# A change to a kernel

A Trainium2 kernel in raw Bass. Each change is traced through the code before it is run; then its result is given, and at the end why.

## The inputs

From the reference program:

~~~python
D_MODEL = 1024
BATCH = 1
SEQ = 128
DEPTH = 2
DEC_BATCH = 1
DEC_SEQ = 512
PAST_LEN = 128
GRID_W = 64
HEAD_DIM = 64
A_HEADS = 8
A_KV_HEADS = 2
B_HEADS = 8
NA_ROWS = 8
NA_COLS = 16
Q_BLOCK = 128
ROPE_THETA = 10000.0
D_INNER = 2 * D_MODEL
SSD_HEAD_DIM = 64
SSD_HEADS = D_INNER // SSD_HEAD_DIM
SSD_GROUPS = 4
SSD_STATE = 128
SSD_CONV = 5
SSD_CHUNK = 128
D_FF = 2816
N_MOD = 9
N_ATTN_LAYERS = (DEPTH + 1) // 2
N_SSD_LAYERS = DEPTH // 2
EPS = 1e-6
A_Q = A_HEADS * HEAD_DIM
A_KV = A_KV_HEADS * HEAD_DIM
B_W = B_HEADS * HEAD_DIM
ATTN_IN = A_Q + 2 * A_KV + 3 * B_W
ATTN_OUT = A_Q + B_W
SSD_BC = SSD_GROUPS * SSD_STATE
SSD_CONV_DIM = D_INNER + 2 * SSD_BC
SSD_IN = D_INNER + SSD_CONV_DIM + 2 * SSD_HEADS
kernel_name = "hybrid_flow_gqa_natten_ssd_macaron"
~~~

The reference program's inputs, by name, type and shape:

~~~text
x_prompt: float32 [1, 128, 1024]
x_sample: float32 [1, 512, 1024]
cache_attn_k: float32 [1, 1, 128, 2, 64]
cache_attn_v: float32 [1, 1, 128, 2, 64]
cache_na_k: float32 [1, 1, 128, 8, 64]
cache_na_v: float32 [1, 1, 128, 8, 64]
state_ssd_fwd: float32 [1, 1, 32, 64, 128]
state_ssd_bwd: float32 [1, 1, 32, 64, 128]
c: float32 [1, 1024]
c_ctx: float32 [1024]
w_mod: float32 [2, 1024, 9216]
b_mod: float32 [2, 9216]
norm_pre: float32 [2, 3, 1024]
norm_post: float32 [2, 3, 1024]
ffn_w_gate: float32 [2, 2, 1024, 2816]
ffn_w_up: float32 [2, 2, 1024, 2816]
ffn_w_down: float32 [2, 2, 2816, 1024]
attn_w_in: float32 [1, 1024, 2304]
attn_w_out: float32 [1, 1024, 1024]
attn_q_norm: float32 [1, 64]
attn_k_norm: float32 [1, 64]
na_rpb: float32 [1, 8, 15, 31]
ssd_w_in: float32 [1, 1024, 5184]
ssd_conv_w: float32 [1, 5, 3072]
ssd_conv_b: float32 [1, 3072]
ssd_dt_bias: float32 [1, 64]
ssd_a_log: float32 [1, 2, 32]
ssd_d: float32 [1, 32]
ssd_norm: float32 [1, 2048]
ssd_w_out: float32 [1, 2048, 1024]
~~~

## The kernel

This version passes the check below. Parts that the changes do not touch are left out, as marked.

~~~python
import concourse.bass as bass
from concourse import mybir
from contextlib import ExitStack
import numpy as np
F32 = mybir.dt.float32
F32R = mybir.dt.float32r
ACT = mybir.ActivationFunctionType
ALU = mybir.AluOpType
AXX = mybir.AxisListType.X
D = 1024
KD = D // 128
CTX, LAT = 128, 512
T = CTX + LAT
# ... lines 14 to 22 left out
HD = 64
# ... lines 24 to 51 left out
def units_of(phases):
# ... lines 53 to 65 left out
    at, freed, tenant, events = 0, {"dve": 0, "act": 0}, {}, 0
    held = None
    for i, u in enumerate(units):
# ... lines 69 to 73 left out
        u.before = [tenant[b] for b in u.banks if b in tenant]
        for b in u.banks:
            tenant[b] = u
# ... lines 77 to 91 left out
        self.eng, self.sem, self.n = eng, sem, 0
# ... lines 93 to 101 left out
    if j == 0:
        return (0, 1)
    return ((0,) if j < BLK - 1 else ()) if second else (1,)
STATES = [(c, j, g, w) for c, (j, second) in enumerate(CHUNKS) for g in range(GROUPS) for w in state_dirs(j, second)]
class Job:
    def __init__(self, i, kind, t, b):
        self.i, self.kind, self.t, self.b = i, kind, t, b
        na = kind in ("nc", "nl")
        self.tq, self.tk, self.to = (6 + t, 10 + t, 4 + t) if na else (t, 4, t)
        self.n = {"gc": CTX, "nc": CTX, "gl": T, "nl": 2 * WIN + CTX}[kind]
        self.tiles = [(h, j) for h in range(2) for j in range(self.n // 128)]
        self.groups = [self.tiles[q:q + 4] for q in range(0, len(self.tiles), 4)]
WIN = 128
WINDOW = (0, 8, 24, 32)
def attention_jobs():
    kinds = [("gl", t, b) for t in range(4) for b in range(4)] + [("gc", t, 0) for t in range(4)]
# ... lines 118 to 132 stand in the diff
    units = units_of(phases)
    by_name = {(p.name, p.s): p for p in phases}
    last_sub = subs[-1]
    def units_in(p):
        return units[p.u0:p.u1]
    h_event = {(u.p.name[2], u.p.s, u.n // 2, h): u.event
               for u in units if u.p.name in ("guA", "guB") for h in u.hs}
    mod_at, t = {}, FIRST_MODS
    for u in units:
        if not u.place[0] and u.p.name in ("guA", "guB", "dnA"):
            mod_at[u.u] = list(range(t, min(2 * MT, t + (2 if u.p.name == "dnA" and u.p.s == 0 else 1))))
            t += len(mod_at[u.u])
    jobs = attention_jobs()
    z_units = [u for u in units if u.p.name == "sz"]
    ctx = ExitStack()
    with ctx:
        def sb(name, shape, dt=F32):
            return ctx.enter_context(nc.sbuf_tensor(name, shape, dt))
        def sem(name):
            return ctx.enter_context(nc.semaphore(name))
# ... lines 153 to 176 left out
        def at(name, shape, off, dt=F32):
            return nc.alloc_sbuf_tensor_at(name, shape, dt, offset=A0 + off)
# ... lines 179 to 181 left out
        ft = at("ft", [128, KD, T], 61440)
        sg = at("sg", [128, 2, T], 81920)
        ht = at("ht", [128, T], 87040)
        ssq = ht
        first_products = at("first_products", [128, D], 81920)
        sc = (at("sc0", [128, D], 2 * HB), at("sc1", [128, D], 89600))
        cst = sb("cst", [128, 3 * 128])
        gqk = sb("gqk", [128, 2])
        ident, hones, rotm = cst[:, 0:128], cst[:, 128:256], cst[:, 256:384]
        pt = at("pt", [128, 18, T], 0)
        kc = at("kc", [128, 5, 128], 46080)
        vc = at("vc", [128, 5 * 128], 48640)
        trig = at("trig", [128, 2, LAT], 51200)
        vt = at("vt", [128, BLK, 128], 55296)
        vb = at("vb", [128, 512], 57856)
        vn = at("vn", [128, 8, 512], 59904)
# ... lines 198 to 203 stand in the diff
        def at_m(name, shape, off, dt=F32):
            return nc.alloc_sbuf_tensor_at(name, shape, dt, offset=M0 + off)
        xs = at("xs", [128, XT + BCT, T], 0)
        zb = at("zb", [128, 4, T], 51200)
        pad = at("pad", [128, 2, T + 8], 61440)
        cv = at("cv", [128, 2, T + 4], 66624)
        xdt = at("xdt", [128, 2, 512], 61440)
        xw = at("xw", [128, 512], 65536)
        eb = at("eb", [128, 2, 512], 67584)
        cbt = at("cbt", [128, 2, 512], 71680)
        btok = at("btok", [128, 512], 75776)
        so = at("so", [128, 2, 512], 77824)
        tri = at("tri", [128, 4, 128], 81920)
        dtt = at("dtt", [128, BLK, 64], 83968)
        da = at("da", [128, BLK, 64], 85248)
        wdt = at("wdt", [128, 2, BLK, 32], 86528)
# ... lines 220 to 232 left out
        st = sb("st", [128, 4, 4, 2])
        P = ctx.enter_context(nc.psum_tensor("P", [128, 8, 512], F32))
# ... lines 235 to 265 left out
        g_tot = sem("g_tot")
        g_rt = sem("g_rt")
        g_dg = sem("g_dg")
        g_rb = sem("g_rb")
        attn_in = sem("attn_in")
        at_free = sem("at_free")
        tb_in = [sem("tb_in0"), sem("tb_in1")]
        kv_out = sem("kv_out")
        hq_sq = sem("hq_sq")
        hq_sum = sem("hq_sum")
        hq_log = sem("hq_log")
        hq_root = sem("hq_root")
        hq_norm = sem("hq_norm")
        rot_done = sem("rot_done")
        roped = sem("roped")
        va_tr = sem("va_tr")
        v_tr = sem("v_tr")
        v_cp = sem("v_cp")
# ... lines 284 to 293 stand in the diff
        st_in = sem("st_in")
        sb_spill = sem("sb_spill")
        sb_back = [sem("sb_back3"), sem("sb_back4")]
        st_out = [sem("st_out0"), sem("st_out1")]
        z_out = [sem("z_out%d" % i) for i in range(4)]
        z_back = [sem("z_back0"), sem("z_back1"), sem("z_back2")]
        pad_done = sem("pad_done")
        conv_step = sem("conv_step")
        conv_done = sem("conv_done")
        xs_done = sem("xs_done")
        sp_dve = sem("sp_dve")
        sp_act = sem("sp_act")
        dt_tr = sem("dt_tr")
        da_done = sem("da_done")
        dec_sum = sem("dec_sum")
        dec_exp = sem("dec_exp")
# ... lines 310 to 332 left out
        block = ctx.enter_context(nc.Block())
        def two(ap):
            return ap.rearrange("p (b c) -> p b c", b=2)
        def acc(u):
            return P[:, u.banks[0]:u.banks[0] + 2, 0:C] if len(u.hs) == 2 else P[:, u.banks[0], 0:C]
        def tokens(ap, u):
            return two(ap) if len(u.hs) == 2 else half(ap, u.hs[0])
        def half(ap, h):
            return ap[:, C * h:C * h + C]
        def bc_last(ap, n):
            return ap.rearrange("p (a o) -> p a o", o=1).to_broadcast([ap.shape[0], ap.shape[1], n])
        def bc_mid(ap, n):
            return ap.rearrange("p (o b) -> p o b", o=1).to_broadcast([ap.shape[0], n, ap.shape[1]])
        def chunk(j):
            return slice(128 * j, 128 * j + 128)
        def flat(s):
# ... lines 349 to 359 stand in the diff
            return ap.rearrange("p (c r) -> p r c", r=8)
        def queries(ap, job):
            t0 = CTX + 128 * job.b if job.kind in ("gl", "nl") else 0
            return ap[:, t0:t0 + 128]
        PRE, POST = 0, 1
        def norm_no(kind, s):
            return 2 * s + kind
        def norm_bank(kind, s, h):
            return 6 if kind == POST or (s == 0 and h) else 7
        def norm_scale(kind, s, h):
            return P[:, norm_bank(kind, s, h), 0:C]
        def norm_total(kind, s, h):
            return P[:, norm_bank(kind, s, h), C:C + 3]
        ADDED = {PRE: (2, 4, 6), POST: (1, 2, 3, 4, 5, 6)}
        DIRECT = {PRE: (1, 3, 5, 7), POST: (7,)}
# ... lines 375 to 381 left out
        SIDES = (((0, 0, CTX), (1, CTX, C)), ((1, C, T),))
# ... lines 383 to 392 left out
        def _(sp):
# ... lines 394 to 411 left out
            def attention_inputs(p):
                sp.wait_ge(unit_done, p.u0)
                for dst, src in ((gqk[:, :], d["gqk"]), (kc[:, :, :], d["kc"]),
# ... lines 415 to 420 left out
            def ssd_states(p):
# ... lines 422 to 426 left out
                n_ctx = sum(1 for c, *_ in STATES if c < 3)
# ... lines 428 to 440 left out
            mods_due = sorted(mod_at)
# ... lines 442 to 466 left out
        def _(pool):
# ... lines 468 to 480 left out
            def ssd():
# ... lines 482 to 484 left out
                def decay_operand(i):
                    c, j, g = ITEMS[i]
                    for w in range(2):
                        if i:
                            pool.wait_ge(seg_done, 2 * (i - 1) + w + 1)
                        G.tensor_tensor(rb[:, w, :].rearrange("p (h l) -> p h l", h=GH), bc_mid(tri[:, w, :], GH),
                                        bc_last(da[:, j, 32 * w + GH * g:32 * w + GH * g + GH], 128), ALU.mult).then_inc(rb_done, 1)
                def weighted(c, j, g, w):
# ... lines 493 to 495 left out
                    G.tensor_tensor(xw[:, :].rearrange("p (h q) -> p h q", h=GH),
                                    xtok[:, 512 * g:512 * g + 512].rearrange("p (h q) -> p h q", h=GH),
                                    bc_last(wdt[:, w, j, GH * g:GH * g + GH], HD), ALU.mult).then_inc(xw_done, 1)
                for c, (j, second) in enumerate(CHUNKS):
# ... lines 500 to 502 left out
                    for g in range(GROUPS):
                        if second:
# ... lines 505 to 507 left out
                            for w in range(2):
                                if i:
                                    pool.wait_ge(diag_done, i)
                                G.tensor_tensor(xdt[:, w, :].rearrange("p (h q) -> p h q", h=GH),
                                                xtok[:, 512 * g:512 * g + 512].rearrange("p (h q) -> p h q", h=GH),
                                                bc_last(dtt[:, j, 32 * w + GH * g:32 * w + GH * g + GH], HD),
                                                ALU.mult).then_inc(xdt_done, 1)
                        for w in state_dirs(j, second):
                            weighted(c, j, g, w)
            def window(s, place, s_next):
# ... lines 518 to 522 left out
                if where == "L1" and s_next is not None:
                    for k in SQUARES[0].get(i, ()):
# ... lines 525 to 529 left out
            for u in units:
# ... lines 531 to 533 left out
                if u.place[0] == "F0" and s:
                    for k in SQUARES[1].get(u.place[1], ()):
# ... lines 536 to 541 left out
        def _(act):
            def high(u):
# ... lines 544 to 547 left out
                nc.scalar.copy(wh[:, u.u % SPLITS, 0:n], raw[:, u.u % 2, 0:n]).then_inc(hi_done, 1)
# ... lines 549 to 561 left out
            def post_factor(s, k):
                act.wait_ge(fac_ready, 2 * s + 2)
                act.wait_ge(sq_done[0], KD * norm_no(POST, s) + k + 1)
                for c, t0, t1 in SIDES[0]:
                    ins = nc.scalar.activation(ft[:, k, t0:t1], ft[:, k, t0:t1], ACT.Identity, scale=gp[:, k, c:c + 1])
                ins.then_inc(fac_done, 1)
            def root(kind, s, h):
                act.wait_ge(tot_done[h], norm_no(kind, s) + 1)
                act.wait_ge(consts, 1)
                nc.scalar.activation(r3[:, h, 0, :], norm_total(kind, s, h), ACT.Sqrt, bias=eps[:, 0:1], scale=1.0 / D).then_inc(rt_done[h], 1)
# ... lines 572 to 579 left out
            def window0(s, i, last):
# ... lines 581 to 586 left out
                if s < last_sub:
                    for k in SQUARES[0].get(i, ()):
# ... lines 589 to 591 left out
                    for pair in NORMED[0].get(i, ()):
                        for k in (2 * pair, 2 * pair + 1):
                            shifted(s + 1, 0, k)
            def window1(s, i, last):
# ... lines 596 to 598 left out
                for k in SQUARES[1].get(i, ()):
# ... lines 600 to 602 left out
                for pair in NORMED[1].get(i, ()):
                    for k in (2 * pair, 2 * pair + 1):
                        shifted(s, 1, k)
            def head_square(k):
# ... lines 607 to 609 left out
                nc.scalar.square(sqb[:, k % 2, :], pt[:, k, :]).then_inc(hq_sq, 1)
            def head_root(k):
                r = rsb[:, k % 2, :]
                act.wait_ge(hq_sum, k + 1)
                if k >= 2:
                    act.wait_ge(hq_norm, k - 1)
                nc.scalar.activation(two(r), P[:, 6:8, 0:C], ACT.Ln, bias=eps[:, 0:1], scale=1.0 / HD).then_inc(hq_log, 1)
                act.wait_ge(hq_log, k + 1)
                nc.scalar.activation(r, r, ACT.Exp, scale=-0.5).then_inc(hq_root, 1)
            def prepare(i):
                if i == 0:
                    head_square(0)
                if i < 5:
                    head_root(i)
                    if i < 4:
                        head_square(i + 1)
            def load_bias(t):
                act.dma_start(tb[t % 2][:, :], d["bias"][t]).then_inc(tb_in[t % 2], 16)
            def exps(job):
                i, q = job.i, job.i % 4
# ... lines 630 to 636 stand in the diff
            def turn(job):
                i = job.i
                if i >= 2:
                    act.wait_ge(pv_done, i - 1)
# ... lines 641 to 647 stand in the diff
                act.dma_start(d["kv"][:, 0:2, :], pt[:, 4:6, 0:CTX]).then_inc(kv_out, 16)
                act.dma_start(d["kv"][:, 2:10, :], pt[:, 10:18, 0:CTX]).then_inc(kv_out, 16)
                load_bias(0)
                for f in range(4):
                    act.wait_ge(v_tr, f + 1)
                    nc.scalar.copy(vn[:, :, 128 * f:128 * f + 128], flat(f).rearrange("p (b c) -> p b c", b=8)).then_inc(v_cp, 1)
                act.wait_ge(v_tr, 5)
# ... lines 655 to 667 stand in the diff
                A(em[0:64, 0, 0:T], rb[0:64, 0, 0:T], ACT.Exp).then_inc(sp_act, 1)
                act.wait_ge(sp_dve, 2)
                A(rb[0:64, 1, 0:T], em[0:64, 1, 0:T], ACT.Ln).then_inc(sp_act, 1)
                act.wait_ge(ssd_in, 48)
                A(arow, arow, ACT.Exp).then_inc(sp_act, 1)
                act.wait_ge(dec_sum, 1)
                nc.scalar.copy(rt[0:64, :], flat(0)[0:64, 0:T]).then_inc(dec_exp, 1)
                A(wdt[:, :, :, :], P[:, 2, 0:320].rearrange("p (w j h) -> p w j h", w=2, j=BLK), ACT.Exp).then_inc(dec_exp, 1)
                A(cd[:, :, :], P[:, 3, 0:320].rearrange("p (j h) -> p j h", j=BLK), ACT.Exp).then_inc(dec_exp, 1)
                def decays(i):
                    for w in range(2):
                        act.wait_ge(seg_done, 2 * i + w + 1)
                        if i:
                            act.wait_ge(diag_done, i)
                        A(em[:, w, :], P[:, 2 * w:2 * w + 2, :].rearrange("p b c -> p (b c)"), ACT.Exp).then_inc(e_done, 1)
                for c, (j, second) in enumerate(CHUNKS):
                    for k in range(5):
                        act.wait_ge(prep_tr, 5 * c + k + 1)
                        if c:
                            if k < 4:
                                act.wait_ge(xw_done, sum(1 for x in STATES if x[0] < c))
                                act.wait_ge(xdt_done, 2 * sum(1 for x in ITEMS if x[0] < c)) if c > 3 else None
                            else:
                                act.wait_ge(s_sum, sum(1 for x in STATES if x[0] < c))
                        dst = xtok[:, 512 * k:512 * k + 512] if k < 4 else btok[:, :]
                        nc.scalar.copy(dst, P[:, 6 + k % 2, :]).then_inc(prep_cp, 1)
# ... lines 694 to 714 left out
                nc.scalar.activation(r5[:, 0, :], P[:, 7, 256:256 + BLK], ACT.Sqrt, bias=eps[:, 0:1], scale=1.0 / (128 * ZT)).then_inc(g_rt, 1)
                for f in range(ZT):
                    act.wait_ge(y_norm, f + 1)
                    nc.scalar.copy((xh if f < KD else yh)[:, f % KD, :], xs[:, f, :]).then_inc(y_high, 1)
# ... lines 719 to 731 left out
            for u in units:
# ... lines 733 to 755 left out
                elif p.name == "sx":
# ... lines 757 to 759 left out
                    nc.scalar.copy(pad[:, b, 2:2 + CTX], acc(u)[:, 0, 0:CTX])
                    nc.scalar.copy(pad[:, b, CTX + 6:C + 6], acc(u)[:, 0, CTX:C])
                    nc.scalar.copy(pad[:, b, C + 6:T + 6], acc(u)[:, 1, :]).then_inc(pad_done, 1)
# ... lines 763 to 766 left out
                    nc.scalar.activation(xs[:, n, 0:CTX], cv[:, b, 0:CTX], ACT.Silu)
                    nc.scalar.activation(xs[:, n, CTX:T], cv[:, b, CTX + 4:T + 4], ACT.Silu).then_inc(xs_done, 1)
# ... lines 769 to 784 left out
        def _(dve):
# ... lines 786 to 795 left out
            def spread(kind, s, h):
# ... lines 797 to 799 left out
                V.tensor_tensor(dg[:, h, :, :], bc_mid(ident, 3), bc_last(r3[:, h, 1, :], 128), ALU.mult).then_inc(dg_done[h], 1)
            def update(s, h, pair):
                dve.wait_ge(rb_ready[h], norm_no(POST, s) + 1)
                k = 2 * pair
                scale = norm_scale(POST, s, h)
                f2 = ft[:, k:k + 2, C * h:C * h + C]
                if h == 0:
                    dve.wait_ge(fac_done, KD * s + k + 2)
                    me(V.tensor_tensor(f2, f2, bc_mid(scale, 2), ALU.mult))
                else:
                    for j in (k, k + 1):
                        me(V.scalar_tensor_tensor(half(ft[:, j, :], h), half(ft[:, j, :], h), gp[:, j, 1:2], scale,
                                                  ALU.mult, ALU.mult))
# ... lines 813 to 815 left out
            def normed(s, h, k):
                dve.wait_ge(rb_ready[h], norm_no(PRE, s) + 1)
                for c, t0, t1 in SIDES[h]:
                    ins = V.scalar_tensor_tensor(ft[:, k, t0:t1], x[:, k, t0:t1], ga[:, k, c:c + 1],
                                                 norm_scale(PRE, s, h)[:, t0 - C * h:t1 - C * h], ALU.mult, ALU.mult)
# ... lines 821 to 827 left out
            def window0(s, i):
                if i == 0:
                    spread(POST, s, 0)
                for pair in UPDATE[0].get(i, ()):
                    update(s, 0, pair)
                if s < last_sub:
                    if i == PRE_SCALE[0]:
                        spread(PRE, s + 1, 0)
                    for pair in NORMED[0].get(i, ()):
# ... lines 837 to 841 left out
            def window1(s, i):
# ... lines 843 to 846 left out
                for pair in UPDATE[1].get(i, ()):
# ... lines 848 to 850 left out
                for pair in NORMED[1].get(i, ()):
# ... lines 852 to 856 left out
            def mod_tile(t):
# ... lines 858 to 862 left out
                for c in range(2):
                    V.scalar_tensor_tensor(products if c == 0 else w, w, 1.0, sc[c][:, :], ALU.mult, ALU.mult,
                                           accum_out=mod[:, t, c:c + 1]).then_inc(mod_mac, 1)
            def head_norm(k):
                dve.wait_ge(attn_in, 16 * 4)
                dve.wait_ge(hq_root, k + 1)
                V.scalar_tensor_tensor(pt[:, k, :], pt[:, k, :], gqk[:, k // 4:k // 4 + 1], rsb[:, k % 2, :],
                                       ALU.mult, ALU.mult).then_inc(hq_norm, 1)
            def rope(k):
                dve.wait_ge(rot_done, k + 1)
                dve.wait_ge(hq_norm, k + 1)
                V.tensor_tensor(turned[:, :], P[:, 6, :], trig[:, 1, :], ALU.mult).then_inc(at_free, 1)
                me(V.tensor_tensor(pt[:, k, CTX:T], pt[:, k, CTX:T], trig[:, 0, :], ALU.mult))
                me.wait()
                dve.wait_ge(at_free, k + 1)
                V.tensor_tensor(pt[:, k, CTX:T], pt[:, k, CTX:T], turned[:, :], ALU.add).then_inc(roped, 1)
# ... lines 879 to 882 left out
                if i < 5:
                    head_norm(i)
                if i == 6:
                    dve.wait_ge(va_tr, 1)
                    V.tensor_copy(vt[:, :, :], flat(3)[:, 0:T].rearrange("p (b c) -> p b c", b=BLK)).then_inc(at_free, 1)
            def front(job):
                i, q = job.i, job.i % 4
                mx, nm = st[:, 0, q, :], st[:, 1, q, :]
                dve.wait_ge(qk_done, i + 1)
                if job.kind == "nl":
                    w = (0, 1, 1, 2)[job.b]
                    dve.wait_ge(tb_in[job.t % 2], 16 * (job.t // 2 + 1))
                    table = tb[job.t % 2].rearrange("p (h w c) -> p h w c", h=2, w=3)[:, :, w, :]
                    me(V.tensor_tensor(score(job)[:, :, 0:2 * WIN], score(job)[:, :, 0:2 * WIN], table, ALU.add))
                    me.wait()
# ... lines 898 to 931 stand in the diff
                neg, ln = rb[0:64, 0, 0:T], rb[0:64, 1, 0:T]
                dve.wait_ge(freed["dve"], u_dt.freed)
                me(V.tensor_scalar(m, v, 0.0, None, ALU.max))
                me(V.tensor_scalar(neg, v, -1.0, None, ALU.mult))
                me.wait()
                V.tensor_tensor(neg, neg, v, ALU.min).then_inc(sp_dve, 1)
                dve.wait_ge(sp_act, 1)
                V.tensor_scalar(u, e, 1.0, None, ALU.add).then_inc(sp_dve, 1)
                dve.wait_ge(sp_dve, 2)
                me(V.tensor_scalar(neg, u, -1.0, 1e-30, ALU.add, ALU.max))
                me.wait()
                me(V.tensor_scalar(v, neg, 1e-30, None, ALU.is_equal))
                me(V.reciprocal(neg, neg))
                me.wait()
                dve.wait_ge(sp_act, 2)
                me(V.tensor_tensor(neg, neg, ln, ALU.mult))
# ... lines 948 to 950 left out
                me(V.tensor_tensor(neg, neg, e, ALU.mult))
# ... lines 952 to 959 left out
                V.scalar_tensor_tensor(da[:, :, :], dtt[:, :, :], -1.0, bc_mid(arow, BLK), ALU.mult, ALU.mult).then_inc(da_done, 1)
                dve.wait_ge(dec_exp, 3)
                for w in range(2):
                    ins = V.tensor_tensor(wdt[:, w, :, :], wdt[:, w, :, :], dtt[:, :, 32 * w:32 * w + 32], ALU.mult)
                ins.then_inc(wdt_done, 1)
                dve.wait_ge(st_in, 32)
                def take_state(c, j, g, w):
                    n = STATES.index((c, j, g, w))
                    cols = slice(512 * g, 512 * g + 512)
# ... lines 969 to 976 left out
                    decay = bc_last(cd[:, j, 32 * w + GH * g:32 * w + GH * g + GH], HD)
                    if w == 0:
                        src = dst = sf[:, cols]
                    else:
                        src, dst = sbw[:, (4 - j) % 2, cols], sbw[:, (5 - j) % 2, cols]
# ... lines 982 to 985 left out
                    me(V.tensor_tensor(heads(dst), heads(src), decay, ALU.mult))
                    me.wait()
                    V.tensor_tensor(dst, dst, P[:, 7, :], ALU.add).then_inc(s_done, 1)
                for c, (j, second) in enumerate(CHUNKS):
# ... lines 990 to 996 left out
                    for w in range(2):
                        V.tensor_tensor(cbt[:, w, :].rearrange("p (g l) -> p g l", g=GROUPS),
                                        P[:, 7, :].rearrange("p (g l) -> p g l", g=GROUPS),
                                        bc_mid(tri[:, w, :], GROUPS), ALU.mult).then_inc(cbt_done, 1)
                    dve.wait_ge(cbt_done, 2 * (c - 2))
                    for g in range(GROUPS):
                        i = ITEMS.index((c, j, g))
                        for w in range(2):
                            dve.wait_ge(e_done, 2 * i + w + 1)
                            m3 = em[:, w, :].rearrange("p (h l) -> p h l", h=GH)
                            V.tensor_tensor(m3, m3, bc_mid(cbt[:, w, 128 * g:128 * g + 128], GH), ALU.mult).then_inc(m_done, 1)
                        if j:
                            for w in range(2):
                                n = 2 * (i - GROUPS) + w
                                dve.wait_ge(eb_done, n + 1)
                                V.tensor_tensor(eb[:, w, :], eb[:, w, :], P[:, 5, :], ALU.mult).then_inc(offm_done, 1)
# ... lines 1013 to 1016 left out
                        me(V.tensor_tensor(y, y, bc_last(dvec[:, 4 * g:4 * g + 4], 128), ALU.mult))
# ... lines 1018 to 1026 left out
                for f in range(ZT):
                    i = f // 2
                    dve.wait_ge(z_back[i % 3], 16 * (i // 3 + 1))
                    V.tensor_tensor(xs[:, f, :], xs[:, f, :], zin[:, i % 3, f % 2, :], ALU.mult).then_inc(gated, 1)
# ... lines 1031 to 1033 left out
                V.tensor_tensor(rs[:, :].rearrange("p (b c) -> p b c", b=BLK), bc_mid(ident, BLK),
                                bc_last(r5[:, 1, :], 128), ALU.mult).then_inc(g_dg, 1)
                dve.wait_ge(g_rb, 1)
                scale = flat(3)[:, 0:T]
                dve.wait_ge(gated, ZT)
                dve.wait_ge(g_sq, ZT)
                for f in range(ZT + 1):
                    if f < ZT:
                        V.scalar_tensor_tensor(xs[:, f, :], xs[:, f, :], gvec[:, f:f + 1], scale, ALU.mult, ALU.mult).then_inc(y_norm, 1)
# ... lines 1043 to 1056 left out
            def pre_factor(s):
                m0 = SHIFT[s]
                with_bias(m0, 2 * KD)
                V.scalar_tensor_tensor(ga[:, :, :], mod[:, m0 + KD:m0 + 2 * KD, :], 1.0, npre[:, s, :, :],
                                       ALU.add, ALU.mult).then_inc(fac_ready, 1)
            def post_factor(s):
                m0 = SHIFT[s] + 2 * KD
                with_bias(m0, KD)
                V.scalar_tensor_tensor(gp[:, :, :], mod[:, m0:m0 + KD, :], 1.0 if s % 3 == 1 else 0.5, npost[:, s, :, :],
                                       ALU.mult, ALU.mult).then_inc(fac_ready, 1)
# ... lines 1067 to 1076 left out
            for u in units:
# ... lines 1078 to 1102 left out
                if p.name in ("guA", "guB"):
                    if n % 2:
# ... lines 1105 to 1109 left out
                        V.tensor_tensor(t, acc(u), tokens(sg[:, e % 2, :], u), ALU.mult).then_inc(freed["dve"], 2 * len(u.hs))
# ... lines 1111 to 1114 left out
                elif p.name == "ain":
                    if n < 6:
                        ins = V.tensor_copy(tokens(pt[:, n, :], u), acc(u))
                    else:
                        factor = HD ** -0.5 if n < 10 else 1.0
                        turned_grid = grid_columns(pt[:, n, CTX:T])
                        if u.hs[0] == 0:
                            V.tensor_scalar(pt[:, n, 0:CTX], P[:, u.banks[0], 0:CTX], factor, None, ALU.mult)
                            ins = V.tensor_scalar(turned_grid[:, 0:3, :], grid(P[:, u.banks[0], CTX:C]), factor, None, ALU.mult)
                        if u.hs[-1] == 1:
                            ins = V.tensor_scalar(turned_grid[:, 3:8, :], grid(P[:, u.banks[-1], 0:C]), factor, None, ALU.mult)
# ... lines 1126 to 1130 left out
                elif p.name == "sx":
# ... lines 1132 to 1134 left out
                    for k in range(5):
                        src = pad[:, b, k:k + T + 4]
                        if k == 0:
                            V.tensor_scalar(cv[:, b, :], src, w[:, 0:1], w[:, 5:6], ALU.mult, ALU.add).then_inc(freed["dve"], 2)
                            dve.wait_ge(freed["dve"], u.freed)
                        else:
                            ins = V.scalar_tensor_tensor(cv[:, b, :], src, w[:, k:k + 1], cv[:, b, :], ALU.mult, ALU.add)
# ... lines 1142 to 1148 left out
                for t in mod_at.get(u.u, ()):
# ... lines 1150 to 1157 left out
        def _(pe):
# ... lines 1159 to 1165 left out
            def total(kind, s, h, k):
                first = k == DIRECT[kind][0]
                if k == KD - 1:
                    pe.wait_ge(ssq_add[h], added_before(kind, s) + len(ADDED[kind]))
                    sq_total(kind, s, h, 0, first, False)
# ... lines 1171 to 1173 left out
                else:
                    sq_total(kind, s, h, k, first, False).then_inc(sq_sum[h], 1)
            def spread(kind, s, h):
                scale = norm_scale(kind, s, h)
                pe.wait_ge(dg_done[h], norm_no(kind, s) + 1)
                nc.tensor.matmul(scale[:, 0:256], ones[:, :], dg[:, h, 0:2, :].rearrange("p b c -> p (b c)"), start=True, stop=True)
                nc.tensor.matmul(scale[:, 256:C], ones[:, :], dg[:, h, 2, 64:128], start=True, stop=True).then_inc(rb_ready[h], 1)
# ... lines 1181 to 1199 left out
            def unit(u):
                p, s = u.p, u.p.s
                rh, rl = {"dnA": (hh, hl), "dnB": (hh, hl), "soutB": (yh, yl)}.get(p.name, (xh, xl))
                for v in u.before:
                    pe.wait_ge(freed[v.p.freer], v.freed)
                pe.wait_ge(lo_done, u.u + 1)
                for k in range(p.nk):
# ... lines 1207 to 1211 left out
                    if p.name == "aout" and u.n == 0:
                        pe.wait_ge(o_done, 1 + max(job.i for job in jobs if job.to == k))
                    if p.name == "soutA" and u.n == 0:
                        pe.wait_ge(y_split, k + 1)
                    if p.name == "soutB" and u.n == 0:
                        pe.wait_ge(y_split, KD + k + 1)
                    for tenth in range(10):
                        if min(p.nk - 1, tenth * p.nk // 10) == k:
                            if p.name == "ain" and not u.place[0]:
                                prepare(u.n - AHEAD, tenth, s)
                            if u.place[0] == "L1":
                                window0(s, (u.place[1], tenth))
                            if u.place[0] == "F0" and s:
                                window1(s, (u.place[1], tenth))
                    for w, m in ((wh, rh), (wh, rl), (wl, rh)):
                        for i, h in enumerate(u.hs):
                            ins = nc.tensor.matmul(P[:, u.banks[i], 0:C], w[:, u.u % SPLITS, k * 128:(k + 1) * 128],
                                                   m[:, k, C * h:C * h + C],
# ... lines 1230 to 1277 stand in the diff
                        if job.kind == "gc":
                            v = vt[:, 0, cols]
                        elif job.kind == "nc":
                            v = vb[:, own]
                        elif j == m - 1:
                            v = vc[:, cache]
# ... lines 1284 to 1292 stand in the diff
                for f in range(4):
                    for b in range(4):
                        for r in range(2):
                            k0 = CTX + 8 * WINDOW[b] + WIN * r
                            c = 128 * (2 * b + r)
                            ins = nc.tensor.transpose(flat(f)[:, c:c + 128], pt[:, 14 + f, k0:k0 + WIN], ident)
                    ins.then_inc(v_tr, 1)
                pe.wait_ge(v_cp, 3)
                for f in range(4):
# ... lines 1302 to 1316 stand in the diff
                    nc.tensor.matmul(P[:, 6, :], rotm, pt[:, i - 1, CTX:T], start=True, stop=True).then_inc(rot_done, 1)
                if tenth == 5 and i < 5:
                    if i:
                        pe.wait_ge(at_free, i)
                    else:
                        pe.wait_ge(xn_ready[1], KD * (s + 1))
                    pe.wait_ge(hq_sq, i + 1)
                    for b in range(2):
                        ins = nc.tensor.matmul(P[:, 6 + b, 0:C], hones, sqb[:, i % 2, b * C:(b + 1) * C], start=True, stop=True)
                    ins.then_inc(hq_sum, 1)
                if tenth == 0 and i == 6:
                    pe.wait_ge(at_free, 5)
                    for b in range(BLK):
                        ins = nc.tensor.transpose(flat(3)[:, 128 * b:128 * b + 128], pt[:, 5, 128 * b:128 * b + 128], ident)
                    ins.then_inc(va_tr, 1)
            def ssd(u_dt):
# ... lines 1333 to 1336 left out
                for j in range(BLK):
                    ins = nc.tensor.transpose(P[:, 7, 64 * j:64 * j + 64], dtr[0:64, chunk(j)], ident[0:64, 0:64])
# ... lines 1339 to 1363 left out
                for c, (j, second) in enumerate(CHUNKS):
                    for k in range(5):
                        if k >= 2:
                            pe.wait_ge(prep_cp, 5 * c + k - 1)
                        elif c:
                            pe.wait_ge(s_done, sum(1 for x in STATES if x[0] < c))
# ... lines 1370 to 1372 left out
                        for q in range(4):
                            ins = nc.tensor.transpose(P[:, 6 + k % 2, 128 * q:128 * q + 128], xs[:, 4 * k + q, chunk(j)], ident)
# ... lines 1375 to 1388 left out
                    for g in range(GROUPS):
                        i = ITEMS.index((c, j, g))
                        for w in range(2):
                            if j:
# ... lines 1393 to 1401 left out
                                for h in range(GH):
                                    k = 32 * w + GH * g + h
                                    ins = mm(P[64 * (h % 2):64 * (h % 2) + 64, 6, 128 * (h // 2):128 * (h // 2) + 128],
                                             ident[0:64, k:k + 1].to_broadcast([64, 64]), rt[0:64, chunk(j)], start=True, stop=True)
# ... lines 1406 to 1455 left out
def rotary_tables():
    t = np.arange(LAT, dtype=np.int32)
# ... lines 1458 to 1462 left out
def neighbourhood_tables(rpb):
    r, c = np.arange(8), np.arange(16)
    out = np.full((HEADS, 16, 8, 3, 32, 8), NEG, np.float32)
    for w, (q0, k0) in enumerate(((0, 0), (16, 8), (48, 32))):
        first = np.clip(q0 + c - 8, 0, 48)
        for i in range(16):
            for j in range(32):
                if first[i] <= k0 + j < first[i] + 16:
# ... lines 1471 to 1473 left out
def kernel(**inp):
# ... lines 1475 to 1483 left out
    I = {k: np.asarray(v) for k, v in inp.items()}
# ... lines 1485 to 1491 left out
    two = lambda a: np.repeat(a[..., None], 2, axis=-1)
# ... lines 1493 to 1503 left out
    pair = lambda a: a.reshape(2, 4, HD, -1).transpose(1, 0, 2, 3).reshape(8 * HD, -1)
# ... lines 1505 to 1507 left out
    put("kc", np.concatenate([I["cache_attn_k"].reshape(128, 128), I["cache_na_k"].reshape(128, 512)], 1).T.reshape(5, 128, 128).transpose(1, 0, 2))
# ... lines 1509 to 1522 left out
    put("svec", np.concatenate([per_tile(np.repeat(I["ssd_d"][0], HD)), per_tile(I["ssd_norm"][0]),
# ... lines 1524 to 1532 left out
    d["kv"] = nc.dram_tensor("kv_d", (128, 10, CTX), F32, kind="ExternalOutput").ap()
# ... lines 1534 to 1537 left out
    kv = r["kv_d"].transpose(1, 0, 2).reshape(10 * 128, CTX).T
    cut = lambda a, h: a.reshape(1, 1, CTX, h, HD)
    out = (y[None, :CTX], y[None, CTX:], cut(kv[:, 0:128], 2), cut(kv[:, 128:256], 2), cut(kv[:, 256:768], 8),
           cut(kv[:, 768:1280], 8))
    return out + tuple(r["s_ctx_d"][w].T.reshape(1, 1, 32, HD, 128) for w in range(2))
SUBS = (0, 1, 2, 3, 4, 5)
~~~

## The check

Each version is built for the chip and then run in the instruction-level simulator with its race detector on. The run must end, and the outputs must be finite and agree with the reference within bounds. A version can fail by a data race, a semaphore race, a deadlock, NaN or inf, wrong values, a read of memory that it has not written, or a refusal by the build. The simulator fills memory that was never written with NaN and refuses most reads of bytes that still belong to an earlier tile.

## Change 1, to the kernel above

~~~diff
--- before.py
+++ after.py
@@ -118,15 +118,10 @@
     for t in range(4):
         kinds += [("nc", t, 0)] + [("nl", t, b) for b in range(4)]
     jobs = [Job(i, *k) for i, k in enumerate(kinds)]
-    n, tenant = 0, {}
+    n = 0
     for job in jobs:
-        job.g0 = n
-        job.before = []
-        for q in range(len(job.groups)):
-            job.before.append(tenant.get(q))
-            tenant[q] = n
-            n += 1
-        job.g1 = n
+        job.g0, job.g1 = n, n + len(job.groups)
+        n = job.g1
     return jobs
 def build(nc, d, subs):
     phases = [p for s in subs for p in phases_of(s)]
@@ -198,6 +193,7 @@
         pb = at("pb", [128, 2, 2, T], 76288)
         sqb = at("sqb", [128, 2, T], 76288)
         rsb = at("rsb", [128, 2, T], 81408)
+        osc = at("osc", [128, 128], 81408)
         ptr = (at("ptr", [128, 2 * T], 86528), nbuf[:, 0:2 * T])
         turned = at("turned", [128, LAT], 86528)
         tb = (mraw[:, :, :].rearrange("p a b -> p (a b)")[:, 0:6 * 256], at("tb", [128, 6 * 256], 35840))
@@ -284,10 +280,11 @@
         qk_done = sem("qk_done")
         nm_done = sem("nm_done")
         p_done = sem("p_done")
-        pn_done = sem("pn_done")
         tr_done = sem("tr_done")
         ptr_done = sem("ptr_done")
         pv_done = sem("pv_done")
+        o_scaled = sem("o_scaled")
+        o_turned = sem("o_turned")
         o_hi = sem("o_hi")
         o_done = sem("o_done")
         ssd_in = sem("ssd_in")
@@ -349,11 +346,14 @@
             return P[:, 2 * s:2 * s + 2, :].rearrange("p b c -> p (b c)")
         def score(job):
             if job.kind == "gl":
-                return P[:, 0:4, :].rearrange("p (a b) c -> p a (b c)", a=2)[:, :, 0:T]
+                c = 2 * T * (job.i % 2)
+                return P[:, 0:5, :].rearrange("p b c -> p (b c)")[:, c:c + 2 * T].rearrange("p (h c) -> p h c", h=2)
             b = 2 * (job.i % 2)
             return P[:, b:b + 2, 0:job.n]
-        def out_bank(job):
-            return 7 if job.kind == "gl" else 6 + job.i % 2
+        def head_order(job):
+            return (1, 0) if job.kind == "gl" and job.i % 2 == 0 else (0, 1)
+        def turn_bank(g):
+            return 5 + g % 2
         def grid(ap):
             return ap.rearrange("p (r c) -> p r c", c=64)
         def grid_columns(ap):
@@ -630,7 +630,7 @@
                 act.wait_ge(nm_done, i + 1)
                 if i >= 2:
                     act.wait_ge(tr_done, jobs[i - 2].g1)
-                for h in range(2):
+                for h in head_order(job):
                     nc.scalar.activation(pb[:, i % 2, h, 0:job.n], score(job)[:, h, :], ACT.Exp, bias=st[:, 1, q, h:h + 1],
                                          scale=1.0 if job.kind[0] == "n" else HD ** -0.5,
                                          accum_out=st[:, 2, q, h:h + 1]).then_inc(p_done, 1)
@@ -641,7 +641,7 @@
                 for q, group in enumerate(job.groups):
                     act.wait_ge(tr_done, job.g0 + q + 1)
                     n = 128 * len(group)
-                    nc.scalar.copy(ptr[i % 2][:, 512 * q:512 * q + n], P[:, 4 + q, 0:n]).then_inc(ptr_done, 1)
+                    nc.scalar.copy(ptr[i % 2][:, 512 * q:512 * q + n], P[:, turn_bank(job.g0 + q), 0:n]).then_inc(ptr_done, 1)
             def attention(p):
                 act.wait_ge(hq_norm, 5)
                 act.wait_ge(freed["dve"], units[p.u1 - 1].freed)
@@ -655,13 +655,14 @@
                 nc.scalar.copy(vb[:, :], P[:, 4, :]).then_inc(v_cp, 1)
                 act.wait_ge(kv_out, 32)
                 load_bias(1)
-                for i in range(len(jobs) + 1):
-                    if i < len(jobs):
-                        exps(jobs[i])
-                        if jobs[i].kind == "nl" and jobs[i].b == 3 and jobs[i].t < 2:
-                            load_bias(jobs[i].t + 2)
-                    if i:
-                        turn(jobs[i - 1])
+                for n in range(-1, len(jobs)):
+                    if n >= 0:
+                        turn(jobs[n])
+                    if n + 1 < len(jobs):
+                        nxt = jobs[n + 1]
+                        exps(nxt)
+                        if nxt.kind == "nl" and nxt.b == 3 and nxt.t < 2:
+                            load_bias(nxt.t + 2)
             def ssd():
                 A = nc.scalar.activation
                 act.wait_ge(sp_dve, 1)
@@ -898,34 +899,41 @@
                 me(V.reduce_max(mx, score(job), AXX))
                 me.wait()
                 V.tensor_scalar(nm, mx, -1.0 if job.kind[0] == "n" else -HD ** -0.5, None, ALU.mult).then_inc(nm_done, 1)
-            def shares(job):
+            def one_over(job):
                 i, q = job.i, job.i % 4
                 dve.wait_ge(p_done, 2 * i + 2)
                 me(V.reciprocal(st[:, 3, q, :], st[:, 2, q, :]))
+            def scale(job):
+                i, q = job.i, job.i % 4
                 me.wait()
-                for h in range(2):
-                    p = pb[:, i % 2, h, 0:job.n]
-                    V.tensor_scalar(p, p, st[:, 3, q, h:h + 1], None, ALU.mult).then_inc(pn_done, 1)
+                dve.wait_ge(pv_done, i + 1)
+                V.tensor_tensor(osc[:, :].rearrange("p (h c) -> p h c", h=2), P[:, 7, 0:128].rearrange("p (h c) -> p h c", h=2),
+                                bc_last(st[:, 3, q, :], HD), ALU.mult).then_inc(o_scaled, 1)
             def take(job):
                 i = job.i
-                o = P[:, out_bank(job), 0:128]
+                o = P[:, 7, 128:256]
                 if job.kind == "nl":
                     o = o.rearrange("p (c r) -> p r c", r=8)
                     hi, lo = [grid(m[:, job.to, CTX:T])[:, :, 16 * job.b:16 * job.b + 16] for m in (xh, xl)]
                 else:
                     hi, lo = [queries(m[:, job.to, :], job) for m in (xh, xl)]
-                dve.wait_ge(pv_done, i + 1)
+                dve.wait_ge(o_turned, i + 1)
                 V.tensor_copy(hi, o).then_inc(o_hi, 1)
                 dve.wait_ge(o_hi, i + 1)
                 V.tensor_tensor(lo, o, hi.bitcast(F32), ALU.subtract).then_inc(o_done, 1)
             def attention(p):
-                for i in range(len(jobs) + 2):
-                    if 1 <= i <= len(jobs):
-                        shares(jobs[i - 1])
-                    if i < len(jobs):
-                        front(jobs[i])
-                    if i >= 2:
-                        take(jobs[i - 2])
+                near = 1 + sum(1 for job in jobs if job.kind == "gl")
+                for n in range(-1, len(jobs) + 1):
+                    if n >= 1:
+                        scale(jobs[n - 1])
+                    if n + 1 < near:
+                        front(jobs[n + 1])
+                    if n >= 1:
+                        take(jobs[n - 1])
+                    if near <= n + 2 < len(jobs):
+                        front(jobs[n + 2])
+                    if 0 <= n < len(jobs):
+                        one_over(jobs[n])
                 dve.wait_ge(kv_out, 32)
             def ssd(u_dt):
                 v, m, e, u = dtr[0:64, :], rs[0:64, :], em[0:64, 0, 0:T], em[0:64, 1, 0:T]
@@ -1230,48 +1238,74 @@
                                                    start=(k == 0 and w is wh and m is rh),
                                                    stop=(k == p.nk - 1 and w is wl))
                 ins.then_inc(unit_done, 1)
-            def scores_of(job):
+            def pieces(job, h):
+                base = 2 * T * (job.i % 2) + T * h
+                edges = sorted({0, LAT, T} | {512 * b - base for b in range(6) if 0 < 512 * b - base < T} | ({384} if base == 0 else set()))
+                out = []
+                for a, b in zip(edges, edges[1:]):
+                    rows = slice(64 * h, 64 * h + 64)
+                    keys = kc[rows, 0, a - LAT:b - LAT] if a >= LAT else pt[rows, job.tk, CTX + a:CTX + b]
+                    out.append(((base + a) // 512, slice(a, b), keys))
+                return out
+            def is_first(job, h, piece):
+                bank, cols, keys = piece
+                if job.i % 2 == 0:
+                    return cols.stop <= 384
+                return cols.start >= (256 if h == 0 else 128) and not (h == 1 and cols.start >= LAT)
+            def global_scores(job, first):
+                both = [[(h, x) for x in pieces(job, h) if is_first(job, h, x) == first] for h in range(2)]
+                for n in range(max(len(both[0]), len(both[1]))):
+                    for mine in both:
+                        if n < len(mine):
+                            h, (bank, cols, keys) = mine[n]
+                            ins = nc.tensor.matmul(score(job)[:, h, cols], queries(pt[64 * h:64 * h + 64, job.tq, :], job), keys,
+                                                   start=True, stop=True)
+                return ins
+            def scores_first(job):
                 i = job.i
                 if job.kind == "gl":
-                    pe.wait_ge(v_cp, 2)
-                    if i:
-                        pe.wait_ge(p_done, 2 * i)
-                else:
-                    pe.wait_ge(p_done, max(2 * (i - 1), 32))
+                    if i < 2:
+                        pe.wait_ge(v_cp, (2, 5)[i])
+                    else:
+                        pe.wait_ge(p_done, 2 * (i - 1))
+                    global_scores(job, True)
+                    return
+                pe.wait_ge(p_done, 2 * (i - 1))
                 halves = [slice(64 * h, 64 * h + 64) for h in range(2)]
                 if job.kind in ("gc", "nc"):
                     for h, rows in enumerate(halves):
                         ins = nc.tensor.matmul(score(job)[:, h, :], queries(pt[rows, job.tq, :], job), pt[rows, job.tk, 0:CTX], start=True, stop=True)
                 else:
-                    n = LAT if job.kind == "gl" else 2 * WIN
+                    n = 2 * WIN
                     for h, rows in enumerate(halves):
-                        keys = pt[rows, job.tk, CTX:T]
-                        if job.kind == "nl":
-                            keys = keys[:, 8 * WINDOW[job.b]:8 * WINDOW[job.b] + 2 * WIN]
+                        keys = pt[rows, job.tk, CTX + 8 * WINDOW[job.b]:CTX + 8 * WINDOW[job.b] + n]
                         nc.tensor.matmul(score(job)[:, h, 0:n], queries(pt[rows, job.tq, :], job), keys, start=True, stop=True)
                     for h, rows in enumerate(halves):
                         ins = nc.tensor.matmul(score(job)[:, h, n:n + CTX], queries(pt[rows, job.tq, :], job),
-                                               kc[rows, 0 if job.kind == "gl" else 1 + job.t, :], start=True, stop=True)
+                                               kc[rows, 1 + job.t, :], start=True, stop=True)
                 ins.then_inc(qk_done, 1)
+            def scores_rest(job):
+                if job.i:
+                    pe.wait_ge(p_done, 2 * (job.i - 1) + 1)
+                global_scores(job, False).then_inc(qk_done, 1)
             def turn(job):
                 i = job.i
+                pe.wait_ge(p_done, 2 * i + 2)
                 for q, group in enumerate(job.groups):
-                    if job.before[q] is None:
-                        pe.wait_ge(v_cp, 5)
-                    else:
-                        pe.wait_ge(ptr_done, job.before[q] + 1)
-                    pe.wait_ge(pn_done, 2 * i + group[-1][0] + 1)
+                    g = job.g0 + q
+                    if g >= 2:
+                        pe.wait_ge(ptr_done, g - 1)
                     for c, (h, j) in enumerate(group):
-                        ins = nc.tensor.transpose(P[:, 4 + q, 128 * c:128 * c + 128], pb[:, i % 2, h, 128 * j:128 * j + 128], ident)
+                        ins = nc.tensor.transpose(P[:, turn_bank(g), 128 * c:128 * c + 128], pb[:, i % 2, h, 128 * j:128 * j + 128], ident)
                     ins.then_inc(tr_done, 1)
             def weigh(job):
                 i = job.i
                 pe.wait_ge(ptr_done, job.g1)
                 if i >= 1:
-                    pe.wait_ge(o_done, i if job.kind == "gl" else i - 1)
+                    pe.wait_ge(o_done, i)
                 m = job.n // 128
-                for j in range(m):
-                    for h in range(2):
+                for h in range(2):
+                    for j in range(m):
                         cols = slice(64 * h, 64 * h + 64)
                         cache = slice(64 * h, 64 * h + 64) if job.kind == "gl" else slice(128 * (1 + job.t) + 64 * h, 128 * (1 + job.t) + 64 * h + 64)
                         own = slice(128 * job.t + 64 * h, 128 * job.t + 64 * h + 64)
@@ -1284,9 +1318,11 @@
                         else:
                             v = vt[:, 1 + j, cols] if job.kind == "gl" else vn[:, 2 * job.b + j, own]
                         c = 128 * (m * h + j)
-                        ins = nc.tensor.matmul(P[64 * h:64 * h + 64, out_bank(job), 0:128], v, ptr[i % 2][:, c:c + 128],
-                                               start=(j == 0), stop=(j == m - 1))
+                        ins = nc.tensor.matmul(P[:, 7, 64 * h:64 * h + 64], ptr[i % 2][:, c:c + 128], v, start=(j == 0), stop=(j == m - 1))
                 ins.then_inc(pv_done, 1)
+            def turn_back(job):
+                pe.wait_ge(o_scaled, job.i + 1)
+                nc.tensor.transpose(P[:, 7, 128:256], osc[:, :], ident).then_inc(o_turned, 1)
             def attention(p):
                 pe.wait_ge(freed["dve"], units[p.u1 - 1].freed)
                 pe.wait_ge(at_free, 6)
@@ -1302,15 +1338,18 @@
                     ins = nc.tensor.transpose(P[:, 4, 128 * f:128 * f + 128], pt[:, 14 + f, 0:CTX], ident)
                 ins.then_inc(v_tr, 1)
                 pe.wait_ge(roped, 5)
-                for i in range(len(jobs) + 2):
-                    if i < len(jobs) and (jobs[i].kind == "gl" or jobs[i - 1].kind == "gl"):
-                        scores_of(jobs[i])
-                    if i + 1 < len(jobs) and jobs[i].kind != "gl":
-                        scores_of(jobs[i + 1])
-                    if i >= 2:
-                        weigh(jobs[i - 2])
-                    if 1 <= i <= len(jobs):
-                        turn(jobs[i - 1])
+                scores_first(jobs[0])
+                for n in range(-1, len(jobs) + 1):
+                    if n + 1 < len(jobs) and jobs[n + 1].kind == "gl":
+                        scores_rest(jobs[n + 1])
+                    if 0 <= n < len(jobs):
+                        turn(jobs[n])
+                    if n >= 1:
+                        turn_back(jobs[n - 1])
+                    if n + 2 < len(jobs):
+                        scores_first(jobs[n + 2])
+                    if 0 <= n < len(jobs):
+                        weigh(jobs[n])
             def prepare(i, tenth, s):
                 if tenth == 0 and 1 <= i <= 5:
                     pe.wait_ge(hq_norm, i)
~~~

### Trace

Step 1. Inventory in diff order.
- `attention_jobs`: `job.before` goes; `g0` and `g1` become running totals.
- Buffers: `osc = at("osc", [128, 128], 81408)` is new, beside `pb`, `sqb`, `rsb`, `ptr`.
- Semaphores: `pn_done` goes; `o_scaled` and `o_turned` arrive.
- `score`: gl jobs occupy 1280 columns each inside banks 0-4. `head_order` and `turn_bank` (banks 5, 6) are new; `out_bank` goes.
- ACT: `exps` follows `head_order`, `turn` copies from `turn_bank`, and the loop runs `turn(n)` then `exps(n + 1)`.
- DVE: `shares` becomes `one_over` and `scale` (bank 7 into `osc`). `take` reads bank 7 columns 128:256. The loop is reordered with `near`.
- PE: scores are split into first and rest, `turn` changes its waits, `weigh` swaps operands into bank 7 columns 0:128, and `turn_back` is new.

Step 2. Groups. A gl job has n = 640, so 10 tiles and 3 groups: job 0 has g 0..2, job 1 g 3..5. Group g uses bank 5 + g%2. PE waits `ptr_done >= g - 1` for g >= 2, which means group g-2 has been copied. ACT copies the other bank meanwhile. The banks alternate cleanly.

Step 3. gl score pieces. An even job has base 0: h0 pieces (0,384) and (384,512) in bank 0, (512,640) in bank 1; h1 (0,384) in bank 1, (384,512) and (512,640) in bank 2. First are the two (0,384) pieces. An odd job has base 1280: h0 (0,256) in bank 2, (256,512) and (512,640) in bank 3; h1 (0,128) in bank 3, (128,512) and (512,640) in bank 4. First are h0's two bank 3 pieces and h1 (128,512). No piece crosses a bank, and all columns are covered.

Step 4. Does sharing bank 2 collide? The Trainium skill's PSUM page makes two engines in one bank and quadrant an error. `scores_rest(i)` waits `p_done >= 2*(i-1)+1`, the first exp of job i-1. With `head_order`, an even job does h1 first (banks 1, 2) and an odd job h0 first (banks 2, 3). Thus bank 2 is released before job i writes it. The second exp then reads banks 0-1 or 3-4, which job i does not touch. `front(i)` waits `qk_done`, issued after that. `scores_first(i)` waits `p_done >= 2*(i-1)`, so job i-2 is fully read. For job 0, `v_cp >= 2` covers banks 0-3; for job 1, 5 covers bank 4. No collision there.

Step 5. Switch to the other kinds. gl jobs are 0..15 and `near` is 17. At DVE n = 14, `front(15)` runs alone; at n = 15, `front(16)` then `front(17)`; at n = 16, `front(18)`. The last call is `front(39)` at n = 37. Each job is fronted once, in order. On PE, `scores_first(16)` comes at n = 14 with `p_done >= 30` and banks 0-1, while job 15 sits in banks 2-4. `scores_first(17)` comes at n = 15 with `p_done >= 32`. `qk_done` increments stay in job order.

Step 6. Deadlock at n = 1? PE runs `scores_rest(2)` (`p_done` 3), `turn(1)` (`p_done` 4), `turn_back(0)` (`o_scaled` 1), `scores_first(3)`, `weigh(1)` (`o_done` 1). DVE runs `scale(0)` (`pv_done` 1, from `weigh(0)` at n = 0), `front(2)` (`qk_done` 3), `take(0)` (`o_turned` 1). ACT runs `turn(1)`, then `exps(2)`. Every wait names something issued earlier in this order. At n = 40 only `scale(39)`, `turn_back(39)` and `take(39)` remain. No cycle.

Step 7. `weigh` shapes: the stationary operand `ptr[...][:, c:c + 128]` is keys by queries and v is keys by 64, so the output is queries by 64 in bank 7. Heads run one after the other, so head 1's start clears bits only after head 0's sum is complete. `weigh(i)` waits `o_done >= i`, after both reads in `take(i-1)`. `scale` takes one PSUM input and one SBUF broadcast, legal on VectorE. Its `me.wait()` covers the reciprocal of `one_over`. `turn_back` yields head-dim by queries, which `take` expects.

Step 8. Does `osc` have bytes of its own? `at` offsets are bytes per partition: `ft` is 8*640*4 = 20480 bytes at 61440 and ends at 81920, where `sg` begins. `pb` is [128, 2, 2, 640] fp32 at 76288, so 2*2*640*4 = 10240 bytes, ending at 86528, where `ptr[0]` begins. Its slot 1 begins at 76288 + 5120 = 81408. `osc` takes 81408..81920, exactly `pb[:, 1, 0, 0:128]`. The address suits dead `rsb` but lies inside live `pb`.

Step 9. Can timing keep the two users apart? Take job 1. `exps(1)` writes `pb[:, 1, h, :]` on ACT after `nm_done >= 2`, from `front(1)` at DVE n = 0. `turn(1)` on PE reads `pb[:, 1, 0, 0:128]` as its first tile, after `p_done >= 4`. `scale(0)` on DVE writes `osc` after only
`dve.wait_ge(pv_done, i + 1)`, here `pv_done >= 1`, and `me.wait()`.
`pv_done` 1 comes from `weigh(0)`, which needs `ptr_done >= 3` and nothing of job 1's exps. DVE's earlier waits reach `p_done >= 2` in `one_over(0)`. So `scale(0)` has no wait for `exps(1)`, which ACT issues straight after `turn(0)`, nor for PE's `turn(1)`.

Step 10. What follows? If `exps(1)` writes first, `scale(0)` may overwrite job 1's head 0 probabilities before `turn(1)` transposes them. If `scale(0)` writes first, `exps(1)` overwrites `osc` before `turn_back(0)`, because PE places `turn_back(0)` after `turn(1)`, which waits for `p_done >= 4`. The only good schedule has `turn(1)` read before `scale(0)` writes, and no semaphore enforces it. The pattern repeats for every odd job: job 15 has all 640 columns, job 17 the first 128.

Step 11. Other `osc` neighbours: `rsb` is finished, since ACT waits `hq_norm >= 5` before attention. `scale(n)` follows `take(n-1)`, which waited `o_turned`, so the previous `osc` read is over. Only the `pb` overlap stands. The left-out lines do not bear on the two printed allocations.

Step 12. Weighing. Scores, banks, job order and semaphores hold. The one fault is `osc` lying on `pb` slot 1: a DVE write against an ACT write and a PE read of the same SBUF bytes, with no ordering. It is first met at `scale(0)` against `exps(1)` and `turn(1)`, and the absence of order does not depend on schedule. The race detector should report it before any comparison of values, which would probably be wrong too. The forecast is a data race.

Verdict before the run: it fails with a data race (chance of passing: 3 in 100).

### Result

The version failed with a data race.

~~~text
PsumBankConflict: PSUM bank conflict (core 0): PE WRITE(P) and the earlier PE WRITE(P) both use PSUM bank 1, partitions 0-31, and nothing orders them: the earlier instruction is PE instruction #4174 and engine PE is only synchronized with PE instructions through #4160. PSUM collision: two Tensor Engine matmuls from different row tiles (stationary operands at SBUF partitions 64 and 0, tiling mode 64x128) write the same PSUM bank quadrant (partitions 0-127 and 0-127) without ordering. The PE array runs different row tiles of one tiling mode concurrently; on trn2 this is NRT error 1004 (PSUM_COLLISION) at 4 or more fp32 columns per matmul and silently wrong sums at 1-2 columns.
Prior Instruction I-15995 :  PE Matmult out=[dt.float32@P_set+640:[[4096, 128], [1, 384]]] in=[dt.float32@pt_57_set+739968:[[11520, 64], [1, 384]], dt.float32@pt_57_set+737408:[[11520, 64], [1, 128]]] start_tensor_calc=True stop_tensor_calc=True tile_size=(64, 128) tile_position=(64, 0) 
Current Instruction I-15998 :  PE Matmult out=[dt.float32@P_set+512:[[4096, 128], [1, 128]]] in=[dt.float32@kc_58_set:[[640, 64], [1, 128]], dt.float32@pt_57_set+128:[[11520, 64], [1, 128]]] start_tensor_calc=True stop_tensor_calc=True tile_size=(64, 128) tile_position=(0, 0) 
~~~

## Trying a fix

The message names two PE writes to bank 1. `P_set+640`, 384 columns, row tile 64, is job 0's head 1 piece (0,384), issued by `global_scores(job, True)`. `P_set+512`, 128 columns from `kc` on row tile 0, is head 0's piece (512,640), issued by `scores_rest`. Queue order alone does not separate row tiles. Odd jobs repeat it in bank 3: head 0's first pieces, then head 1's (0,128). The wait on `p_done` counts the previous job's exp and does not cover this job's first pieces. The first/rest split over `score`'s packed banks set it off. A repair needs PE to wait for the completion of its own first pieces; a count on their last matmul serves every gl job, job 0 included. Step 8's `osc` fault also stands: 81408 lies inside `pb` slot 1. `trig` at 51200 is dead after `rope`, so `osc` can lie there.

~~~diff
--- before.py
+++ after.py
@@ -194,5 +194,5 @@
         sqb = at("sqb", [128, 2, T], 76288)
         rsb = at("rsb", [128, 2, T], 81408)
-        osc = at("osc", [128, 128], 81408)
+        osc = at("osc", [128, 128], 51200)
         ptr = (at("ptr", [128, 2 * T], 86528), nbuf[:, 0:2 * T])
         turned = at("turned", [128, LAT], 86528)
@@ -279,4 +279,5 @@
         v_cp = sem("v_cp")
         qk_done = sem("qk_done")
+        qk_first = sem("qk_first")
         nm_done = sem("nm_done")
         p_done = sem("p_done")
@@ -1269,5 +1270,5 @@
                     else:
                         pe.wait_ge(p_done, 2 * (i - 1))
-                    global_scores(job, True)
+                    global_scores(job, True).then_inc(qk_first, 1)
                     return
                 pe.wait_ge(p_done, 2 * (i - 1))
@@ -1286,4 +1287,5 @@
                 ins.then_inc(qk_done, 1)
             def scores_rest(job):
+                pe.wait_ge(qk_first, job.i + 1)
                 if job.i:
                     pe.wait_ge(p_done, 2 * (job.i - 1) + 1)
~~~

Each gl job raises `qk_first` once, in job order, before its `scores_rest` waits for `job.i + 1`, so no cycle arises and both shared banks are ordered. Within either half, the two heads use different banks. `osc` takes 51200..51712, and `scale(0)` follows `pv_done`, hence `roped >= 5`, so `trig` is finished. The remaining risks are one more semaphore, a left-out user of `trig`'s bytes, and a later race that this one hid. A pass is likely. Chance of passing: 83 in 100.

The patched version passed the check.

The run confirms that the patched version passes; it was not run on a chip. The patch cures both faults: `qk_first` orders the row tiles in banks 1 and 3, and `osc` leaves `pb`. It gives up the overlap between job 0's last first piece and its rest. No run tested the `osc` hunk alone, so its need is recounted, not reported. That `trig` has no later reader is likely, since it rests partly on left-out lines.

## Why change 1 failed

The deciding rule is in the message and on the Trainium skill's PSUM page: different row tiles may not write one bank at the same time, and software must order them. Program order on PE does not count as that order.

The old `score` gave head 0 banks 0-1 and head 1 banks 2-3, so gl heads never shared a bank. By the PSUM page a chip may fail as well: such writes, when they overlap in time, raise error 1004 at 4 or more columns.

The trace in hindsight. The forecast was right, but by another cause: steps 8 to 10 decided it on `osc`, while the message reports PE against PE in bank 1.

Step 4's "No collision there" is false: it weighed PE against the exps, the copies and `front`, not one row tile's matmuls against the other's. Step 12's "Scores, banks, job order and semaphores hold" and "The one fault is `osc`" are false: the bank 1 conflict is another fault, met earlier, in `scores_rest(jobs[0])`, for want of a semaphore wait.

The `osc` overlap recounts correctly (76288 + 5120 = 81408) but was not reported. The patched version lacks it, and its pass supports step 6's finding of no cycle.

To carry over. When a change lets matmuls share a PSUM bank, as two heads' packed scores do here, list for each bank the stationary operands' start partitions. Where matmuls from different row tiles of one tiling mode write the same quadrants of one bank, look for a semaphore wait, either direct or through a chain of waits, or an explicit drain that orders them, even though both are on PE.
